# A change to a kernel

A Trainium2 kernel in Tile for eight cores. Each change is traced through the code before it is run; then its result is given, and at the end why.

## The inputs

From the reference program:

~~~python
D_MODEL = 2048
BATCH = 1
SEQ = 512
DEPTH = 1
GRID_W = 64
CTX_LEN = 256
MLA_HEADS = 8
MLA_NOPE = 128
MLA_ROPE = 64
MLA_V = 128
Q_LORA = 512
KV_LORA = 256
ROPE_THETA = 10000.0
Q_BLOCK = 128
ML_HEADS = 4
ML_QK = 128
ML_V = 256
ML_INNER = ML_HEADS * ML_V
ML_CONV = 3
CHUNK = 64
N_GATES = 4 * ML_HEADS
D_FF = 5632
FFN_CONV = 3
MIX_WIDTH = MLA_HEADS * MLA_V + ML_INNER
OFF_CKV = Q_LORA
OFF_KR = Q_LORA + KV_LORA
OFF_U = OFF_KR + MLA_ROPE
OFF_V = OFF_U + ML_INNER
OFF_O = OFF_V + ML_INNER
OFF_G = OFF_O + ML_INNER
IN_COLS = OFF_G + N_GATES
ALPHA = (2.0 * DEPTH) ** 0.25
BETA = (8.0 * DEPTH) ** -0.25
EPS = 1e-6
N_MOD = 6
kernel_name = "hybrid_mla_mlstm_convffn_dit"
~~~

The reference program's inputs, by name, type and shape, before any split over the cores:

~~~text
x: bfloat16 [1, 512, 2048]
c: bfloat16 [1, 2048]
ctx: bfloat16 [1, 256, 2048]
c_ctx: bfloat16 [2048]
w_ada: bfloat16 [1, 2048, 12288]
b_ada: bfloat16 [1, 12288]
w_in: bfloat16 [1, 2048, 3920]
g_q: bfloat16 [1, 512]
w_uq: bfloat16 [1, 512, 1536]
g_kv: bfloat16 [1, 256]
w_ukv: bfloat16 [1, 256, 2048]
ml_conv_w: bfloat16 [1, 3, 1024]
ml_conv_b: bfloat16 [1, 1024]
w_mq: bfloat16 [1, 4, 256, 128]
w_mk: bfloat16 [1, 4, 256, 128]
b_gate: bfloat16 [1, 16]
g_hn: bfloat16 [1, 4, 256]
w_out: bfloat16 [1, 2048, 2048]
ln1_g: bfloat16 [1, 2048]
ln1_b: bfloat16 [1, 2048]
w_up: bfloat16 [1, 2048, 11264]
ffn_conv_w: bfloat16 [1, 3, 5632]
ffn_conv_b: bfloat16 [1, 5632]
w_down: bfloat16 [1, 5632, 2048]
ln2_g: bfloat16 [1, 2048]
ln2_b: bfloat16 [1, 2048]
~~~

## The kernel

This version passes the check below. Parts that the changes do not touch are left out, as marked.

~~~python
from contextlib import ExitStack
import numpy as np
import concourse.bass as bass
import concourse.tile as tile
from concourse import mybir
F32 = mybir.dt.float32
BF = mybir.dt.bfloat16
HF = mybir.dt.float16
ACTF = mybir.ActivationFunctionType
ALU = mybir.AluOpType
AX = mybir.AxisListType
ALL = ("core_a", "core_b", "hbm")
GROUPS = [list(range(8))]
ALPHA = 2.0 ** 0.25
EPS = 1e-6
OFF_U, OFF_V, OFF_O, OFF_G = 832, 1856, 2880, 3904
DFF = 5632
FC = 704
def input_shard_spec():
    return {
        "w_uq": (None, None, ALL),
        "w_ukv": (None, None, ALL),
# ... lines 23 to 42 left out
    tab = np.zeros((128, 3 * 512 + 256), np.float16)
# ... lines 44 to 51 left out
def kernel(tc: tile.TileContext, ins: dict, outs: list) -> None:
    nc = tc.nc
    V, S, P, T, Y = nc.vector, nc.scalar, nc.gpsimd, nc.tensor, nc.sync
    pid = Y.partition_id()
# ... lines 56 to 60 left out
    def bc(ap, shape):
        return ap.broadcast_to(shape)
    es = ExitStack()
    with es:
        pw = es.enter_context(tc.sbuf_pool(name="pw", bufs=1))
        ps = es.enter_context(tc.psum_pool(name="ps", bufs=3))
        def big(name, dt=F32):
            return ps.tile([128, 1024 if dt == F32 else 2048], dt, name=name, tag="b", bufs=2)
        def small(name, dt=F32):
            return ps.tile([128, 512 if dt == F32 else 1024], dt, name=name, tag="s", bufs=4)
        def exchange(name, out, in_, **kw):
            with tc.collective(replica_groups=GROUPS, shared_outs=[out], sems=1, stream=name) as cc:
                inc = cc.remote_dma_broadcast_einops(out, in_, remote_sem=cc.sems[0], **kw)
                cc.wait_inc(cc.sems[0], inc, acquire=[out])
        def gather(name, out, in_):
            exchange(name, out, in_, repeat="R p f -> S p R f")
        def scatter(name, out, in_):
            exchange(name, out, in_, rearrange="R p S f -> S p R f")
        def table_set(name, users):
            ld = S.preload_act_table_set(name)
            tc.keep_in_program_order(ld)
            return ld
        csr = pw.tile([128, 2, 16], BF, name="csr")
        cst = pw.tile([128, 2, 16], F32, name="cst")
        cs = pw.tile([128, 16, 2], HF, name="cs")
        tab = pw.tile([128, 1792], HF, name="tab")
        identf = pw.tile([128, 128], F32, name="identf")
        jf = pw.tile([128, 128], F32, name="jf")
        ntri = pw.tile([128, 2, 128], F32, name="ntri")
        onesf = pw.tile([128, 128], F32, name="onesf")
        idl = pw.tile([128, 128], BF, name="idl")
        idh = pw.tile([128, 128], HF, name="idh")
        ida = pw.tile([128, 128], HF, name="ida")
        onesb = pw.tile([128, 3, 128], HF, name="onesb")
        va = pw.tile([96, 128], BF, name="va")
        vb = pw.tile([128, 128], BF, name="vb")
        ve = pw.tile([10, 128], BF, name="ve")
        VE = pw.tile([128, 10], F32, name="VE")
        VA = pw.tile([128, 96], F32, name="VA")
        VB = pw.tile([128, 128], F32, name="VB")
        wout = pw.tile([128, 2, 2048], BF, name="wout")
        xo = pw.tile([128, 2, 16, 32], HF, name="xo")
        dupm, swpm = tab[:, 1536:1664], tab[:, 1664:1792]
        pbs = ExitStack()
        pb = pbs.enter_context(tc.sbuf_pool(name="pb", bufs=1, side="right"))
        def after(dma, inst):
            tc.add_manual_dep(dma.ins, inst.ins.name, mybir.DependencyInfo(mybir.DependencyClass.Sync, mybir.DependencyReason.DATA), reason="paced load")
        paced = []
        def paced_load(out, in_, dep=None):
            d = Y.dma_start(out=out, in_=in_)
            if dep is not None:
                after(d, dep)
            if len(paced) >= 3:
                after(d, paced[-3])
            paced.append(d)
        order = ExitStack()
        ET = mybir.EngineType
        order.enter_context(tc.manual_schedule(engines={ET.PE, ET.DVE, ET.Activation, ET.SP}))
        lat_off = Y.snap(pid * 128 + (pid // 7) * 2896)
        Y.dma_start(out=csr[:, 0, :], in_=ins["c"][0].rearrange("(p k) -> p k", p=128))
        Y.dma_start(out=csr[:, 1, :], in_=ins["c_ctx"][:].rearrange("(p k) -> p k", p=128))
        S.dma_start(out=va[:], in_=ins["b_ada"][0].rearrange("(r c) -> r c", c=128))
        S.preload_act_table_set("silu_and_others")
        S.dma_start(out=ve[0:3, :], in_=ins["ml_conv_w"][0])
        S.dma_start(out=ve[3:4, :], in_=ins["ml_conv_b"][:])
        S.dma_start(out=ve[4:8, :], in_=ins["g_q"][0].rearrange("(r c) -> r c", c=128))
        S.dma_start(out=ve[8:10, :], in_=ins["g_kv"][0].rearrange("(r c) -> r c", c=128))
        bg16 = pb.tile([128, 16], BF, name="bg16")
        S.dma_start(out=bg16[:], in_=bc(ins["b_gate"][0:1, :], [128, 16]))
        xn = pw.tile([128, 6, 2048], BF, name="xn", tag="A")
        xns = [xn[:, t, :] for t in range(6)]
        def load_x(t):
            src = ins["x"][0, t * 128:(t + 1) * 128, :] if t < 4 else ins["ctx"][0, (t - 4) * 128:(t - 3) * 128, :]
            return Y.dma_start(out=xn[:, t, :], in_=src)
        wada = ins["w_ada"][0].rearrange("(p k) n -> p k n", k=16)
        ada1 = [pw.tile([128, 12, 512], BF, name="ada1", tag="C"), pw.tile([128, 4, 512], BF, name="ada1b", tag="C2")]
        win = ins["w_in"][0].rearrange("(k p) n -> p k n", p=128)
        wz = pw.tile([128, 16, 512], BF, name="wz", tag="D")
        w_lat, w_u, w_o, w_v = (wz[:, :, 128 * i:128 * i + 128] for i in range(4))
        wq_r = pb.tile([128, 4, 192], BF, name="wq_r", tag="t15", bufs=2)
        wkv = pb.tile([128, 2, 256], BF, name="wkv")
        wmq = pb.tile([128, 2, 128], BF, name="wmq")
        wmk = pb.tile([128, 2, 128], BF, name="wmk")
# ... lines 144 to 160 left out
        def diag_select(t, pattern, cm, op, fill, base=0):
            P.affine_select(t, t, pattern=pattern, compare_op=op, fill=fill, base=base, channel_multiplier=cm)
# ... lines 163 to 177 left out
        sel33 = pb.tile([33, 2, 128], F32, name="sel33")
# ... lines 179 to 181 left out
        GP = pb.tile([128, 6, 33], F32, name="GP")
        P.memset(GP[:], 0.0)
        epsT = pb.tile([128, 1], F32, name="epsT")
# ... lines 185 to 188 left out
        ub = pb.tile([128, 772], HF, name="ub", tag="s3", bufs=4)
        V.memset(ub[:], 0.0)
        v1 = pb.tile([128, 6, 130], HF, name="v1")
        V.memset(v1[:, :, 128:130], 1.0)
        xT = pw.tile([128, 16, 768], HF, name="xT", tag="B")
        def trans(t):
            for g in range(2):
                tp = ps.tile([128, 8, 128], BF, name="tp", tag="s", bufs=4)
                for k in range(8):
                    T.transpose(tp[:, k, :], xns[t][:, (8 * g + k) * 128:(8 * g + k + 1) * 128], idl[:])
                if g == 0:
                    S.copy(xT[:, 0:8, t * 128:(t + 1) * 128], tp[:])
                else:
                    V.tensor_copy(xT[:, 8:16, t * 128:(t + 1) * 128], tp[:])
        trans(0)
        tv = ps.tile([128, 1024], BF, name="tv", tag="s", bufs=4)
        T.transpose(tv[:, 0:96], va[:], idl[0:96, 0:96])
        V.tensor_copy(VA[:], tv[:, 0:96])
        tv2 = ps.tile([128, 1024], BF, name="tv2", tag="s", bufs=4)
        T.transpose(tv2[:, 0:10], ve[:], idl[0:10, 0:10])
        V.tensor_copy(VE[:], tv2[:, 0:10])
        mps = [ps.tile([128, 2, 512], F32, name=f"mp{i}", tag="b", bufs=2) for i in range(2)]
# ... lines 211 to 213 left out
        ms = pb.tile([128, 8], F32, name="ms")
        mg = pb.tile([128, 8, 8], F32, name="mg")
# ... lines 216 to 220 left out
        mod1 = pb.tile([128, 32, 2], F32, name="mod1")
# ... lines 222 to 224 left out
        hT = xT
        for h in range(2):
            P.tensor_copy(xo[:, h], xT[:, :, bass.ds(pid_p * 32 + h * 256, 32)])
        def modulate(e, k, a, b, c):
            if e is S:
                S.activation(hT[:, k, a:b], xT[:, k, a:b], ACTF.Identity, scale=mod1[:, 16 + k, c:c + 1], bias=mod1[:, k, c:c + 1])
            else:
                e.tensor_scalar(hT[:, k, a:b], xT[:, k, a:b], mod1[:, 16 + k, c:c + 1], mod1[:, k, c:c + 1], ALU.mult, ALU.add)
# ... lines 233 to 236 left out
        def proj(name, w):
            za, zb = small(name + "a"), small(name + "b")
            for k in range(16):
                T.matmul(za[:], w[:, k, :], hT[:, k, 0:512], start=(k == 0), stop=(k == 15))
            for k in range(16):
                T.matmul(zb[:, 0:256], w[:, k, :], hT[:, k, 512:768], start=(k == 0), stop=(k == 15))
            return za, zb
        a2a = pw.tile([128, 16, 768], BF, name="a2a", tag="A")
        a2b = pw.tile([128, 16, 256], BF, name="a2b", tag="R", bufs=2)
        def load_a2a(h, dep):
            paced_load(a2a[:, 4 * h:4 * h + 4, :], wada[:, 4 * h:4 * h + 4, bass.ds(pid * 1024 + 4096, 768)], dep)
        load_a2a(0, dl[3])
        bg4 = pb.tile([128, 4], F32, name="bg4")
        V.tensor_copy(bg4[:].unsqueeze(2), bg16[:].rearrange("p (g h) -> p g h", h=4)[:, :, bass.ds(mh_v, 1)])
        lat = pb.tile([128, 768], HF, name="lat", tag="t15", bufs=2)
        latg = pw.tile([128, 8, 768], HF, name="latg", tag="X", bufs=2)
        za, zb = proj("zl", w_lat)
        V.tensor_copy(lat[:, 0:512], za[:])
        gather("lat", latg[:, :, 0:512], lat[:, 0:512])
        lat_done = S.copy(lat[:, 512:768], zb[:, 0:256])
        gather("latc", latg[:, :, 512:768], lat[:, 512:768])
        after(Y.dma_start(out=wq_r[:], in_=ins["w_uq"][0].rearrange("(k p) n -> p k n", p=128)), lat_done)
        Y.dma_start(out=wkv[:], in_=ins["w_ukv"][0].rearrange("(k p) n -> p k n", p=128))
        Y.dma_start(out=tab[:], in_=tab_d[:])
        Y.dma_start(out=wmq[:], in_=ins["w_mq"][0, 0].rearrange("(c p) n -> p c n", p=128))
        Y.dma_start(out=wmk[:], in_=ins["w_mk"][0, 0].rearrange("(c p) n -> p c n", p=128))
        load_a2a(1, None)
        paced_load(w_v, win[:, :, bass.ds(pid * 128 + OFF_V, 128)])
        za, zb = proj("zu", w_u)
        S.copy(ub[:, 1:513], za[:])
        ub_done = S.copy(ub[:, 515:771], zb[:, 0:256])
        u1 = pb.tile([128, 770], F32, name="u1", tag="s3", bufs=4)
        us = pb.tile([128, 770], HF, name="us")
        V.tensor_scalar(u1[:], ub[:, 1:771], VE[:, 1:2], VE[:, 3:4], ALU.mult, ALU.add)
        ue = pb.tile([128, 770], F32, name="ue", tag="s3", bufs=4)
        wq = pb.tile([128, 4, 256], HF, name="wq")
        for k in range(4):
            gq = VE[:, 4 + k:5 + k]
            P.tensor_scalar(wq[:, k, 0:192], wq_r[:, k, :], gq, None, ALU.mult)
            sv = wq_r[:, k, 128:192].rearrange("p (g h f) -> p g h f", g=2, h=2)
            dv = wq[:, k, 192:256].rearrange("p (g h f) -> p g h f", g=2, h=2)
            P.tensor_scalar(dv, sv[:, :, ::-1, :], gq, None, ALU.mult)
        wkh = pb.tile([128, 2, 256], HF, name="wkh")
        for k in range(2):
            P.tensor_scalar(wkh[:, k, :], wkv[:, k, :], VE[:, 8 + k:9 + k], None, ALU.mult)
        zo = small("zo")
        def o_proj(b):
            for k in range(16):
                T.matmul(zo[:, b * 128:(b + 1) * 128], hT[:, k, b * 128:(b + 1) * 128], w_o[:, k, :], start=(k == 0), stop=(k == 15))
        o_proj(0)
        zg = small("zg")
        zgv = zg[:, 0:24].rearrange("p (j g) -> p g j", g=4)
        gsel = idh[:, 112:128].rearrange("p (g h) -> p g h", h=4)[:, :, bass.ds(mh_t, 1)].rearrange("p g o -> p (g o)")
        for j, c in enumerate((4, 5, 0, 1, 2, 3)):
            T.matmul(zg[:, 4 * j:4 * j + 4], latg[:, 7, c * 128:(c + 1) * 128], gsel, start=True, stop=True)
        gs = pb.tile([128, 4, 6], F32, name="gs")
# ... lines 293 to 300 left out
        la = pb.tile([128, 2, 6], F32, name="la")
        lf = pb.tile([128, 2, 6], F32, name="lf")
        lc = pb.tile([128, 2, 6], F32, name="lc")
# ... lines 304 to 309 left out
        for d in range(2):
            V.tensor_tensor_scan(lc[:, d, :], onesf[:, 0:6], lf[:, d, :], 0.0, ALU.mult, ALU.add)
        Bp = small("Bp")
        Bv = Bp[:, 0:12].rearrange("p (d j) -> p d j", d=2)
        for d in range(2):
            T.matmul(Bv[:, d, :], ntri[:, d, :], lf[:, d, :], start=True, stop=False)
            T.matmul(Bv[:, d, :], onesf[:], lc[:, d, :], start=False, stop=True)
        sqk = pb.tile([128, 2, 768], HF, name="sqk", tag="s3", bufs=4)
        V.tensor_tensor(sqk[:], latg[:, 4:6, :], latg[:, 4:6, :], ALU.mult)
        V.tensor_scalar(ue[:], ue[:], 1e30, 1.0, ALU.min, ALU.add)
        so = pb.tile([128, 4, 128], HF, name="so")
        sof = so[:].rearrange("p b d -> p (b d)")
        S.activation(ue[:], ue[:], ACTF.Ln)
        ueh = pb.tile([128, 770], HF, name="ueh", tag="t15", bufs=2)
        S.activation(ueh[:], ue[:], ACTF.Exp, scale=-1.0)
        S.copy(sof, zo[:])
        Gn = pb.tile([128, 2, 6], F32, name="Gn")
        V.tensor_tensor(Gn[:], ig, Bv, ALU.subtract)
        gr = small("gr")
        T.matmul(gr[:, 0:6], jf[:], Gn[:, 1, :], start=True, stop=True)
        V.tensor_copy(GP[:, :, 0], Gn[:, 0, :])
        Bs = pb.tile([128, 2, 6], F32, name="Bs")
        V.tensor_copy(Bs[:], Bv)
        V.tensor_copy(GP[:, :, 32], gr[:, 0:6])
        sqq = pb.tile([128, 4, 512], HF, name="sqq", tag="PT")
        V.tensor_tensor(sqq[:], latg[:, 0:4, 0:512], latg[:, 0:4, 0:512], ALU.mult)
        rp = big("rp")
        for j in range(6):
            T.matmul(rp[0:33, j * 128:(j + 1) * 128], GP[:, j, :], identf[:], start=True, stop=True)
        rk = big("rk")
        for a, b in ((0, 512), (512, 768)):
# ... lines 341 to 343 left out
        ug = pw.tile([128, 8, 770], HF, name="ug", tag="X", bufs=2)
# ... lines 345 to 348 left out
        Y.dma_start(out=vb[92:93, :], in_=ins["g_hn"][0])
# ... lines 350 to 353 left out
        Y.dma_start(out=vb[79:82, 0:64], in_=ins["ffn_conv_w"][0, :, 640:704])
        Y.dma_start(out=vb[82:87, :], in_=ins["ffn_conv_b"][0, 0:640].rearrange("(r c) -> r c", c=128))
        Y.dma_start(out=vb[87:88, 0:64], in_=ins["ffn_conv_b"][:, 640:704])
        paced_load(wout[:, 0, :], ins["w_out"][0, bass.ds(pid * 128, 128), :])
        paced_load(wout[:, 1, :], ins["w_out"][0, bass.ds(pid * 128 + 1024, 128), :])
        Mr = pw.tile([128, 768], F32, name="Mr", tag="C2")[0:33]
        V.tensor_tensor_scan(Mr[:], bc(onesf[0:33, 0:1], [33, 768]), rp[0:33, 0:768], 0.0, ALU.mult, ALU.max)
        rkv = pb.tile([128, 768], F32, name="rkv", tag="s3", bufs=4)
        S.activation(rkv[:], rk[:, 0:768], ACTF.Ln, bias=epsT[:, 0:1])
        rkb = pb.tile([128, 768], HF, name="rkb", tag="t15", bufs=2)
        S.activation(rkb[:], rkv[:], ACTF.Exp, scale=-0.5)
        zvs = {}
        def v_mm(c):
            if c % 3 == 0:
                zvs[c // 3] = small("zv")
            zv = zvs[c // 3]
            for k in range(16):
                T.matmul(zv[:, c % 3 * 128:c % 3 * 128 + 128], hT[:, k, c * 128:(c + 1) * 128], w_v[:, k, :], start=(k == 0), stop=(k == 15))
            if c % 3 == 2:
                S.copy(v1[:, c - 2:c + 1, 0:128], zv[:, 0:384].rearrange("p (c d) -> p c d", d=128))
        v_mm(0)
        v_mm(1)
        ckn = pb.tile([128, 2, 768], HF, name="ckn", tag="s3", bufs=4)
        V.tensor_tensor(ckn[:], latg[:, 4:6, :], bc(rkb[:].unsqueeze(1), [128, 2, 768]), ALU.mult)
        Wf = pw.tile([128, 6144], HF, name="Wf", tag="C")
        Wv = Wf[:].rearrange("p (c d t) -> p c d t", c=6, d=2)
        Mn = pb.tile([33, 512], F32, name="Mn", tag="s3", bufs=4)
# ... lines 381 to 384 left out
        def gcol(c, d):
            j = (c + 2) % 6 if d == 0 else 5 - c
            return Gn[:, d, j:j + 1]
        def decay_weights(h):
            b0, hs = 2 * h, h * 256
            Mb = ps.tile([128, 2, 256], F32, name="Mb", tag="s", bufs=4)
            for d in range(2):
                T.matmul(Mb[:, d, :], sel33[:, d, :], Mx[d][:, hs:hs + 256], start=True, stop=True)
            Dt = pb.tile([128, 2, 2, 128], F32, name="Dt", tag="s3", bufs=4)
            for d in range(2):
                gv = Gn[:, 0, 2 + b0:4 + b0] if d == 0 else Gn[:, 1, 4 - b0:6 - b0][:, ::-1]
                V.tensor_tensor(Dt[:, d], Mb[:, d, :].rearrange("p (c t) -> p c t", c=2), bc(gv.unsqueeze(2), [128, 2, 128]), ALU.subtract)
                sg = 1 if d == 0 else -1
                P.affine_select(Dt[:, d], Dt[:, d], pattern=[[0, 2], [sg, 128]], compare_op=ALU.is_ge, fill=1e9, base=0, channel_multiplier=-sg)
            for c in (4, 5):
                for d in range(2):
                    S.activation(Wv[:, c, d, hs:hs + 256], Mb[:, d, :], ACTF.Exp, scale=-1.0, bias=gcol(c, d))
            return Mb, Dt
        def decay_weights_b(h, Mb, Dt):
            b0, hs = 2 * h, h * 256
            for c in range(4):
                d, a, b = (0, 0, 256) if c < b0 else (0, 128, 256) if c == b0 else (1, 0, 128) if c == b0 + 1 else (1, 0, 256)
                S.activation(Wv[:, c, d, hs + a:hs + b], Mb[:, d, a:b], ACTF.Exp, scale=-1.0, bias=gcol(c, d))
            for d in range(2):
                o = b0 * 1152 + d * 512
                dst = Wf[:, o:o + 1152 + 128]
                for i in range(2):
                    S.activation(dst[:, i * 1152:i * 1152 + 128], Dt[:, d, i, :], ACTF.Exp, scale=-1.0)
        def decay_scores(h):
            b0, hs = 2 * h, h * 256
            qks = {}
            for c0 in (4, 0, 2):
                qk = ps.tile([128, 2, 256], F32, name="qk", tag="s", bufs=4)
                for i in range(2):
                    T.matmul(qk[:, i, :], mk[:, (c0 + i) * 128:(c0 + i + 1) * 128], mq[:, hs:hs + 256], start=True, stop=True)
                if c0 == 4:
                    w = Wv[:, 4:6, :, hs:hs + 256]
                    V.tensor_tensor(w, w, bc(qk[:].unsqueeze(2), [128, 2, 2, 256]), ALU.mult)
                elif c0 == b0:
                    for c, d, a, b in ((0, 0, 0, 256), (1, 1, 0, 256), (1, 0, 128, 256), (0, 1, 0, 128)):
                        w = Wv[:, c0 + c, d, hs + a:hs + b]
                        V.tensor_tensor(w, w, qk[:, c, a:b], ALU.mult)
                else:
                    w = Wv[:, c0:c0 + 2, 0 if c0 < b0 else 1, hs:hs + 256]
                    V.tensor_tensor(w, w, qk[:], ALU.mult)
        dw0 = decay_weights(0)
        v_mm(2)
        qpa, qpb = small("qpa"), small("qpb")
        for j, qp in enumerate((qpa, qpb)):
            for k in range(4):
                T.matmul(qp[:], wq[:, k, j * 128:(j + 1) * 128], latg[:, k, 0:512], start=(k == 0), stop=(k == 3))
        qn = pb.tile([128, 512], HF, name="qn")
        qr = pb.tile([128, 512], HF, name="qr")
        V.tensor_copy(qn[:], qpa[:])
        V.tensor_tensor(qr[:], qpb[:], tab[:, 1024:1536], ALU.mult)
        PT = pb.tile([128, 6, 512], HF, name="PT", tag="PT")
        aT = pb.tile([128, 512], HF, name="aT")
        mixT = pb.tile([128, 512], HF, name="mixT")
        hmx = pb.tile([128, 4, 128], F32, name="hmx")
        probs = {}
        def scores(q):
            sp = ps.tile([128, 2, 512], F32, name="sp", tag="b", bufs=2)
            for h in range(2):
                T.matmul(sp[:, h, 0:384], qn[:, q * 128:(q + 1) * 128], kn[:, h * 384:(h + 1) * 384], start=True, stop=False)
                T.matmul(sp[:, h, 0:384], qr[:, q * 128:(q + 1) * 128], kr[:, h * 384:(h + 1) * 384], start=False, stop=True)
            mx = pb.tile([128, 4], F32, name="mx", tag="mx", bufs=4)
            V.tensor_reduce(mx[:, 0:1], sp[:, :, 0:384], AX.XY, ALU.max)
            V.scalar_tensor_tensor(mx[:, 1:2], mx[:, 0:1], -1.0, sc[:, q:q + 1], ALU.mult, ALU.mult)
            pr = pb.tile([128, 768], HF, name="pr", tag="pr", bufs=2)
            S.activation(pr[:].rearrange("p (h n) -> p h n", h=2), sp[:, :, 0:384], ACTF.Exp, scale=sc[:, q:q + 1], bias=mx[:, 1:2], accum_out=mx[:, 2:3])
            probs[q] = (pr, mx)
        def prob_t(q):
            pr, mx = probs[q]
            V.reciprocal(mx[:, 3:4], mx[:, 2:3])
            dg = pb.tile([128, 128], HF, name="dg", tag="dg", bufs=4)
            V.tensor_scalar(dg[:], idh[:], mx[:, 3:4], None, ALU.mult)
            for g in range(2):
                tp = small("ptp")
                for i in range(3):
                    c = 3 * g + i
                    T.matmul(tp[:, i * 128:(i + 1) * 128], pr[:, c * 128:(c + 1) * 128], dg[:], start=True, stop=True)
                dst = PT[:, 3 * g:3 * g + 3, q * 128:(q + 1) * 128]
                srcv = tp[:, 0:384].rearrange("p (c n) -> p c n", c=3)
                if g == 0:
                    V.tensor_copy(dst, srcv)
                else:
                    S.copy(dst, srcv)
        def mla_out(h):
            ap_ = small("ap")
            for c in range(6):
                T.matmul(ap_[:, 0:256], av[:, c, :], PT[:, c, h * 256:(h + 1) * 256], start=(c == 0), stop=(c == 5))
            S.copy(aT[:, h * 256:(h + 1) * 256], ap_[:, 0:256])
        def mlstm_half(h):
            st = pb.tile([128, 2, 2], F32, name="st", tag="st", bufs=2)
            for i in range(2):
                b = 2 * h + i
                npt = ps.tile([128, 2, 256], F32, name="npt", tag="s", bufs=4)
                for d in range(2):
                    cl = [4, 5] + (list(range(0, b + 1)) if d == 0 else list(range(b, 4)))
                    for n, c in enumerate(cl):
                        T.matmul(npt[:, d, 0:129], Wv[:, c, d, b * 128:(b + 1) * 128], v1[:, c, 0:129], start=(n == 0), stop=(n == len(cl) - 1))
                rr = pb.tile([128, 2], F32, name="rr", tag="rr", bufs=2)
                S.activation(rr[:].unsqueeze(2), npt[:, :, 128:129], ACTF.Abs)
                V.tensor_tensor(rr[:], rr[:], ec[:, b, :], ALU.max)
                V.reciprocal(rr[:], rr[:])
                h1 = pb.tile([128, 128], F32, name="h1", tag="h1", bufs=2)
                V.tensor_scalar(h1[:], npt[:, 0, 0:128], rr[:, 0:1], None, ALU.mult)
                V.scalar_tensor_tensor(hmx[:, b, :], npt[:, 1, 0:128], rr[:, 1:2], h1[:], ALU.mult, ALU.add, accum_out=st[:, i, 0:1])
                S.activation(h1[:], hmx[:, b, :], ACTF.Square, accum_out=st[:, i, 1:2])
            sg = pb.tile([128, 8, 4], F32, name="sg", tag="sg", bufs=2)
            gather(f"stat{h}", sg[:], st[:].rearrange("p b s -> p (b s)"))
            return sg
        def head_norm(h, sg):
            pm = pb.tile([128, 2, 2], F32, name="pm", tag="pm", bufs=2)
            mr = pb.tile([128, 3, 2], F32, name="mr", tag="mr", bufs=2)
            V.tensor_tensor(pm[:].rearrange("p b s -> p (b s)").unsqueeze(1), sg[:, bass.ds(mh_v * 2, 1), :], sg[:, bass.ds(mh_v * 2 + 1, 1), :], ALU.add)
            V.tensor_scalar(pm[:], pm[:], 1.0 / 256, None, ALU.mult)
            V.tensor_tensor(mr[:, 0, :], pm[:, :, 0], pm[:, :, 0], ALU.mult)
            V.tensor_tensor(mr[:, 1, :], pm[:, :, 1], mr[:, 0, :], ALU.subtract)
            V.tensor_scalar(mr[:, 1, :], mr[:, 1, :], 0.0, EPS, ALU.max, ALU.add)
            S.activation(mr[:, 1, :], mr[:, 1, :], ACTF.Ln)
            S.activation(mr[:, 2, :], mr[:, 1, :], ACTF.Exp, scale=-0.5)
            tps = small("tps", HF)
            for i in range(2):
                b = 2 * h + i
                hn = pb.tile([128, 128], HF, name="hn", tag="hn", bufs=2)
                first = V.tensor_scalar(hn[:], hmx[:, b, :], pm[:, i, 0:1], mr[:, 2, i:i + 1], ALU.subtract, ALU.mult)
                V.tensor_tensor(hn[:], hn[:], so[:, b, :], ALU.mult)
                T.transpose(tps[:, i * 128:(i + 1) * 128], hn[:], idh[:])
            S.mul(mixT[:, h * 256:(h + 1) * 256], tps[:, 0:256], ghn[:, 0:1])
            return first
        def out_half(h):
            hs = slice(h * 256, (h + 1) * 256)
            snd = pw.tile([128, 2, 8, 8, 32], BF, name=f"snd{h}", tag="X", bufs=2)
            rcv = pw.tile([128, 2, 8, 256], BF, name=f"rcv{h}", tag="R", bufs=2)
            for g in range(8):
                for j in range(2):
                    d = j * 8 + g
                    yp = small("yp")
                    T.matmul(yp[:, 0:256], wout[:, 0, d * 128:(d + 1) * 128], aT[:, hs], start=True, stop=False)
                    T.matmul(yp[:, 0:256], wout[:, 1, d * 128:(d + 1) * 128], mixT[:, hs], start=False, stop=True)
                    src = yp[:, 0:256].rearrange("p (s t) -> p s t", s=8)
                    if j == 0:
                        S.mul(snd[:, j, :, g, :], src, gate1[:, d:d + 1])
                    else:
                        V.tensor_scalar(snd[:, j, :, g, :], src, gate1[:, d:d + 1], None, ALU.mult)
            for j in range(2):
                scatter(f"rs1{h}{j}", rcv[:, j], snd[:, j].rearrange("p s k t -> p s (k t)"))
            return rcv
        pl = es.enter_context(tc.sbuf_pool(name="pl", bufs=1))
        def layer_norm(nm, rcv, resid, n):
            w = 16 * n
            r = small(nm + "r")
            parts = [rcv[:, j] for j in range(2)] if len(rcv.shape) == 4 else [rcv]
            pn = 16 // len(parts)
            for j, part in enumerate(parts):
                o = r[:, j * pn * n:(j + 1) * pn * n]
                T.matmul(o, ida[:], resid[:, j * pn:(j + 1) * pn, :], start=True, stop=False)
                for i in range(8):
                    T.matmul(o, idh[:], part[:, i, :], start=False, stop=(i == 7))
            r16 = pl.tile([128, 16, n], HF, name=nm + "r16", tag="r16", bufs=2)
            sq = pl.tile([128, 16, n], BF, name=nm + "sq", tag="sq", bufs=1)
            rv = r[:, 0:w].rearrange("p (k t) -> p k t", k=16)
            S.copy(r16[:], rv)
            V.tensor_tensor(sq[:], r16[:], r16[:], ALU.mult)
            sp = small(nm + "s")
            for j, src in ((0, r16), (1, sq)):
                for k in range(16):
                    T.matmul(sp[:, j * n:(j + 1) * n], onesb[:, 1, :], src[:, k, :], start=(k == 0), stop=(k == 15))
            m = pl.tile([128, 2, n], F32, name=nm + "m", tag="m", bufs=2)
            mh = pl.tile([128, 2, n], HF, name=nm + "mh", tag="mh", bufs=2)
            V.tensor_copy(mh[:, 0, :], sp[:, 0:n])
            S.activation(m[:, 0, :], sp[:, 0:n], ACTF.Square)
            V.tensor_tensor(m[:, 1, :], sp[:, n:2 * n], m[:, 0, :], ALU.subtract)
            V.tensor_scalar(m[:, 1, :], m[:, 1, :], 0.0, EPS, ALU.max, ALU.add)
            S.activation(m[:, 1, :], m[:, 1, :], ACTF.Ln)
            S.activation(mh[:, 1, :], m[:, 1, :], ACTF.Exp, scale=-0.5)
            V.tensor_tensor(r16[:], r16[:], bc(mh[:, 0:1, :], [128, 16, n]), ALU.subtract)
            V.tensor_tensor(r16[:], r16[:], bc(mh[:, 1:2, :], [128, 16, n]), ALU.mult)
            return r16
        def affine(out, r, g, b, n=32, paired=False):
            if paired:
                ov = out[:].rearrange("p (i s) t -> p s i t", i=2)
            else:
                ov = out[:].rearrange("p (s i) t -> p s i t", i=2)
            rv = r[:].rearrange("p (s i) t -> p s i t", i=2)
            gv = bc(g.rearrange("p (s i) -> p s i", i=2).unsqueeze(3), [128, 8, 2, n])
            bv = bc(b.rearrange("p (s i) -> p s i", i=2).unsqueeze(3), [128, 8, 2, n])
            V.tensor_tensor(ov[:, 0:7], rv[:, 0:7], gv[:, 0:7], ALU.mult)
            for k in (14, 15):
                S.activation(ov[:, 7, k - 14, :], r[:, k, :], ACTF.Identity, scale=g[:, k:k + 1], bias=b[:, k:k + 1])
            V.tensor_tensor(ov[:, 0:7], ov[:, 0:7], bv[:, 0:7], ALU.add)
        x1h = pl.tile([128, 2, 16, 32], HF, name="x1h")
        def ln1_half(h, rcv):
            n1 = layer_norm(f"a{h}", rcv, xo[:, h], 32)
            h2 = pl.tile([128, 16, 32], HF, name="h2", tag="h2", bufs=2)
            affine(h2, n1, lnA[:], lnB[:])
            t1 = pl.tile([128, 16, 32], HF, name="t1", tag="t1", bufs=1)
            P.tensor_tensor(t1[:], n1[:], bc(VB[:, 0:16].unsqueeze(2), [128, 16, 32]), ALU.mult)
            h2g = pw.tile([128, 8, 512], HF, name=f"h2g{h}", tag="X", bufs=2)
            gather(f"ag{h}", h2g[:], h2[:].rearrange("p k t -> p (k t)"))
            P.tensor_tensor(x1h[:, h], t1[:], bc(VB[:, 16:32].unsqueeze(2), [128, 16, 32]), ALU.add)
            return h2g[:].rearrange("p r (k t) -> p r k t", k=16)
        mqk = small("mqk")
        for c in range(2):
            T.matmul(mqk[:], wmq[:, c, :], ug[:, bass.ds(mh_t * 2 + c, 1), 0:512].rearrange("p o n -> p (o n)"), start=(c == 0), stop=(c == 1))
        mq = pb.tile([128, 512], HF, name="mq")
        S.mul(mq[:], mqk[:], 128.0 ** -0.5)
# ... lines 593 to 596 left out
        mk = pb.tile([128, 768], HF, name="mk")
# ... lines 598 to 600 left out
        kpa, kpb = small("kpa"), small("kpb")
        for kp, a, b in ((kpa, 0, 512), (kpb, 512, 768)):
            for k in range(2):
                T.matmul(kp[:, 0:b - a], wkh[:, k, 0:128], ckn[:, k, a:b], start=(k == 0), stop=(k == 1))
        kn = pb.tile([128, 768], HF, name="kn")
        V.tensor_copy(kn[:, 0:512], kpa[:])
        V.tensor_copy(kn[:, 512:768], kpb[:, 0:256])
        av = pb.tile([128, 6, 128], HF, name="av")
        for g in range(2):
            vps = small("vps")
            for i in range(3):
                c = 3 * g + i
                for k in range(2):
                    T.matmul(vps[:, i * 128:(i + 1) * 128], ckn[:, k, c * 128:(c + 1) * 128], wkh[:, k, 128:256], start=(k == 0), stop=(k == 1))
            S.copy(av[:, 3 * g:3 * g + 3, :].rearrange("p c d -> p (c d)"), vps[:, 0:384])
        kr = pb.tile([128, 768], HF, name="kr")
        ka = small("ka")
        T.matmul(ka[:], dupm, latg[:, 6, 0:512], start=True, stop=True)
        kb = small("kb")
        T.matmul(kb[:], swpm, latg[:, 6, 0:512], start=True, stop=True)
        k1 = pb.tile([128, 512], F32, name="k1", tag="s3", bufs=4)
        k2 = pb.tile([128, 512], F32, name="k2", tag="s3", bufs=4)
        V.tensor_tensor(k1[:], ka[:], tab[:, 0:512], ALU.mult)
        V.tensor_tensor(k2[:], kb[:], tab[:, 512:1024], ALU.mult)
        P.tensor_tensor(kr[:, 0:512], k1[:], k2[:], ALU.add)
        kc = small("kc")
        T.matmul(kc[:, 0:256], dupm, latg[:, 6, 512:768], start=True, stop=True)
        V.tensor_copy(kr[:, 512:768], kc[:, 0:256])
        rq = small("rq")
        for t in range(4):
            for k in range(4):
                T.matmul(rq[:, t:t + 1], sqq[:, k, t * 128:(t + 1) * 128], onesb[:, 0, 0:1], start=(k == 0), stop=(k == 3))
        sc = pb.tile([128, 4], F32, name="sc")
        S.activation(sc[:], rq[:, 0:4], ACTF.Ln, scale=1.0 / 512, bias=epsT[:, 0:1])
        S.activation(sc[:], sc[:], ACTF.Exp, scale=-0.5)
        V.tensor_scalar(sc[:], sc[:], 192.0 ** -0.5, None, ALU.mult)
        decay_scores(0)
        for c in range(3, 6):
            v_mm(c)
        ecp = small("ecp")
        ecv = ecp[:, 0:8].rearrange("p (b d) -> p b d", d=2)
        for b in range(4):
            T.matmul(ecv[:, b, :], Mn[:, b * 128:(b + 1) * 128], identf[0:33, 0:33:32], start=True, stop=True)
        ec = pb.tile([128, 4, 2], F32, name="ec")
        V.tensor_tensor(ec[:, :, 0], ecv[:, :, 0], Bs[:, 0, 2:6], ALU.add)
        V.tensor_tensor(ec[:, :, 1], ecv[:, :, 1], Bs[:, 1, 2:6][:, ::-1], ALU.add)
        S.activation(ec[:], ec[:], ACTF.Exp, scale=-1.0)
        scores(0)
        scores(1)
        sg0 = mlstm_half(0)
        tv3 = ps.tile([128, 1024], BF, name="tv3", tag="s", bufs=4)
        T.transpose(tv3[:, 0:128], vb[:], idl[:])
        V.tensor_copy(VB[:], tv3[:, 0:128])
        mp2 = small("mp2")
# ... lines 655 to 658 left out
        ms2 = pb.tile([128, 8], F32, name="ms2")
        mg2 = pb.tile([128, 8, 8], F32, name="mg2")
        ms2_done = V.tensor_copy(ms2[:], mp2[:, 0:8])
        gather("mod2", mg2[:], ms2[:])
        dw1 = decay_weights(1)
        decay_weights_b(1, *dw1)
# ... lines 665 to 667 left out
        scores(2)
        oe = pb.tile([128, 512], F32, name="oe", tag="s3", bufs=4)
        S.activation(oe[:], sof, ACTF.Exp, scale=-1.0)
        V.tensor_scalar(oe[:], oe[:], 1e30, 1.0, ALU.min, ALU.add)
        S.activation(oe[:], oe[:], ACTF.Ln)
        S.activation(sof, oe[:], ACTF.Exp, scale=-1.0)
        decay_scores(1)
        scores(3)
        mod2 = pw.tile([128, 64], F32, name="mod2")
        V.tensor_tensor(mod2[:], mg2[:].rearrange("p r i -> p (r i)"), VA[:, 32:96], ALU.add)
        gate1, gate2 = mod2[:, 0:16], mod2[:, 48:64]
        lnA = pw.tile([128, 16], F32, name="lnA")
        lnB = pw.tile([128, 16], F32, name="lnB")
# ... lines 681 to 684 left out
        ghn = pw.tile([128, 1], F32, name="ghn")
# ... lines 686 to 688 left out
        wg = pw.tile([128, 16, FC], BF, name="wg", tag="B")
        wu = pw.tile([128, 16, FC], BF, name="wu", tag="D")
        wd = pw.tile([128, 6, 2048], BF, name="wd", tag="A")
        def load_up(f0, f1, dep=None):
            for w, off in ((wg, 0), (wu, DFF)):
                for q in range(2):
                    paced_load(w[:, q * 8:q * 8 + 8, f0:f1], wup[:, q * 8:q * 8 + 8, bass.ds(pid * FC + off + f0, f1 - f0)], dep)
                    dep = None
        load_up(0, 256, norm0)
        rcv0 = out_half(0)
        prob_t(2)
        sg1 = mlstm_half(1)
        prob_t(3)
        mla_out(1)
        h2v0 = ln1_half(0, rcv0)
        head_norm(1, sg1)
        rcv1 = out_half(1)
        order.close()
        pe_order = ExitStack()
        pe_order.enter_context(tc.manual_schedule(engines={ET.PE, ET.SP, ET.Activation}))
        pbs.close()
        pe = es.enter_context(tc.sbuf_pool(name="pe", bufs=1, side="right", reuse_waits="tile"))
        wc = pw.tile([128, 16, 128], BF, name="wc", tag="C")
        act = pe.tile([128, 6, 512], BF, name="act")
        P.memset(act[64:128, 5, :], 0.0)
        gb = pe.tile([128, 6, 514], HF, name="gb")
        P.memset(gb[:, :, 0:514:513], 0.0)
        usv = pe.tile([128, 6], F32, name="usv")
        def cv(i, f):
            j = 64 + 5 * i + f if f < 5 else 79 + i
            return j
        load_up(256, 512)
        load_up(512, 704)
        h2v = [h2v0, None]
        V.memset(wd[64:128, 5, :], 0.0)
        for h in range(2):
            for f in range(6):
# ... lines 726 to 740 left out
                c1 = pe.tile([128, 257], F32, name="c1", tag="c1", bufs=2)
# ... lines 742 to 746 left out
                sl = pe.tile([128, 257], F32, name="sl", tag="sl", bufs=2)
# ... lines 748 to 754 left out
                if h == 0 and f == 1:
                    h2v[1] = ln1_half(1, rcv1)
                    V.tensor_copy(wc[:, :, 0:64], wg[:, :, 640:704])
                    V.tensor_copy(wc[:, :, 64:128], wu[:, :, 640:704])
                if h == 0 and f >= 1:
                    q = f - 1
                    paced_load(wd[:, q, :], ins["w_down"][0, q * 128:(q + 1) * 128, :], first_gate)
                    if f == 5:
                        paced_load(wd[0:64, 5, :], ins["w_down"][0, 640:704, :])
        table_set("natural_log_exp_and_others", None)
        class DownPiece:
            def __init__(self, nm, tok, n):
                self.nm, self.tok, self.n = nm, tok, n
                self.snd = pw.tile([128, 8, 16, n], BF, name=f"sd{nm}", tag="X", bufs=2)
                self.rcv = pw.tile([128, 8, 16 * n], BF, name=f"rd{nm}", tag="R", bufs=2)
            def run(self, g0, g1):
                n = self.n
                N = 8 * n
                per = 512 // N
                for g in range(g0, g1):
                    yp = ps.tile([128, per, N], F32, name="fp", tag="s", bufs=4)
# ... lines 776 to 788 left out
        def final_norm(nm, rcv, resid, n):
            n2 = layer_norm(nm, rcv, resid, n)
            ot = pe.tile([128, 16, n], BF, name=nm + "ot", tag="ot", bufs=2)
            affine(ot, n2, VB[:, 32:48], VB[:, 48:64], n, paired=(n == 16))
            return ot
        def emit_out(nm, ot, n, first):
            a = 32 // n
            cols = 512 // a
            fp = ps.tile([128, 1024], BF, name=nm + "fp", tag="s", bufs=4)
# ... lines 798 to 804 left out
            fin = pe.tile([128, cols], BF, name=nm + "fin", tag="fin", bufs=2)
            V.tensor_copy(fin[:, 0:cols // 2], fp[:, 0:cols // 2])
            S.copy(fin[:, cols // 2:cols], fp[:, cols // 2:cols])
            fing = pe.tile([128, 8, cols], BF, name=nm + "fing", tag="fing", bufs=2)
# ... lines 809 to 828 left out
~~~

## The check

Each version is built for the chip and then run in the instruction-level simulator with its race detector on. The run must end, and the outputs must be finite and agree with the reference within bounds. A version can fail by a data race, a semaphore race, a deadlock, NaN or inf, wrong values, a read of memory that it has not written, or a refusal by the build. The simulator fills memory that was never written with NaN and refuses most reads of bytes that still belong to an earlier tile. Tile gives a tile its slot at its first write; tiles of one tag take their slots in the order in which the code first writes them, while other ready work may be reordered; a deadlock over slots is found when the kernel is built.

## Change 1, to the kernel above

~~~diff
--- before.py
+++ after.py
@@ -255,13 +255,13 @@
         gather("lat", latg[:, :, 0:512], lat[:, 0:512])
         lat_done = S.copy(lat[:, 512:768], zb[:, 0:256])
         gather("latc", latg[:, :, 512:768], lat[:, 512:768])
-        after(Y.dma_start(out=wq_r[:], in_=ins["w_uq"][0].rearrange("(k p) n -> p k n", p=128)), lat_done)
+        paced_load(w_v, win[:, :, bass.ds(pid * 128 + OFF_V, 128)], lat_done)
+        Y.dma_start(out=wq_r[:], in_=ins["w_uq"][0].rearrange("(k p) n -> p k n", p=128))
         Y.dma_start(out=wkv[:], in_=ins["w_ukv"][0].rearrange("(k p) n -> p k n", p=128))
         Y.dma_start(out=tab[:], in_=tab_d[:])
         Y.dma_start(out=wmq[:], in_=ins["w_mq"][0, 0].rearrange("(c p) n -> p c n", p=128))
         Y.dma_start(out=wmk[:], in_=ins["w_mk"][0, 0].rearrange("(c p) n -> p c n", p=128))
         load_a2a(1, None)
-        paced_load(w_v, win[:, :, bass.ds(pid * 128 + OFF_V, 128)])
         za, zb = proj("zu", w_u)
         S.copy(ub[:, 1:513], za[:])
         ub_done = S.copy(ub[:, 515:771], zb[:, 0:256])
@@ -279,6 +279,15 @@
         wkh = pb.tile([128, 2, 256], HF, name="wkh")
         for k in range(2):
             P.tensor_scalar(wkh[:, k, :], wkv[:, k, :], VE[:, 8 + k:9 + k], None, ALU.mult)
+        zvs = {}
+        def v_mm(c):
+            if c % 3 == 0:
+                zvs[c // 3] = small("zv")
+            zv = zvs[c // 3]
+            for k in range(16):
+                T.matmul(zv[:, c % 3 * 128:c % 3 * 128 + 128], hT[:, k, c * 128:(c + 1) * 128], w_v[:, k, :], start=(k == 0), stop=(k == 15))
+            if c % 3 == 2:
+                S.copy(v1[:, c - 2:c + 1, 0:128], zv[:, 0:384].rearrange("p (c d) -> p c d", d=128))
         zo = small("zo")
         def o_proj(b):
             for k in range(16):
@@ -314,6 +323,7 @@
         for d in range(2):
             T.matmul(Bv[:, d, :], ntri[:, d, :], lf[:, d, :], start=True, stop=False)
             T.matmul(Bv[:, d, :], onesf[:], lc[:, d, :], start=False, stop=True)
+        v_mm(0)
         sqk = pb.tile([128, 2, 768], HF, name="sqk", tag="s3", bufs=4)
         V.tensor_tensor(sqk[:], latg[:, 4:6, :], latg[:, 4:6, :], ALU.mult)
         V.tensor_scalar(ue[:], ue[:], 1e30, 1.0, ALU.min, ALU.add)
@@ -331,8 +341,7 @@
         Bs = pb.tile([128, 2, 6], F32, name="Bs")
         V.tensor_copy(Bs[:], Bv)
         V.tensor_copy(GP[:, :, 32], gr[:, 0:6])
-        sqq = pb.tile([128, 4, 512], HF, name="sqq", tag="PT")
-        V.tensor_tensor(sqq[:], latg[:, 0:4, 0:512], latg[:, 0:4, 0:512], ALU.mult)
+        v_mm(1)
         rp = big("rp")
         for j in range(6):
             T.matmul(rp[0:33, j * 128:(j + 1) * 128], GP[:, j, :], identf[:], start=True, stop=True)
@@ -362,17 +371,7 @@
         S.activation(rkv[:], rk[:, 0:768], ACTF.Ln, bias=epsT[:, 0:1])
         rkb = pb.tile([128, 768], HF, name="rkb", tag="t15", bufs=2)
         S.activation(rkb[:], rkv[:], ACTF.Exp, scale=-0.5)
-        zvs = {}
-        def v_mm(c):
-            if c % 3 == 0:
-                zvs[c // 3] = small("zv")
-            zv = zvs[c // 3]
-            for k in range(16):
-                T.matmul(zv[:, c % 3 * 128:c % 3 * 128 + 128], hT[:, k, c * 128:(c + 1) * 128], w_v[:, k, :], start=(k == 0), stop=(k == 15))
-            if c % 3 == 2:
-                S.copy(v1[:, c - 2:c + 1, 0:128], zv[:, 0:384].rearrange("p (c d) -> p c d", d=128))
-        v_mm(0)
-        v_mm(1)
+        v_mm(2)
         ckn = pb.tile([128, 2, 768], HF, name="ckn", tag="s3", bufs=4)
         V.tensor_tensor(ckn[:], latg[:, 4:6, :], bc(rkb[:].unsqueeze(1), [128, 2, 768]), ALU.mult)
         Wf = pw.tile([128, 6144], HF, name="Wf", tag="C")
@@ -428,16 +427,8 @@
                     w = Wv[:, c0:c0 + 2, 0 if c0 < b0 else 1, hs:hs + 256]
                     V.tensor_tensor(w, w, qk[:], ALU.mult)
         dw0 = decay_weights(0)
-        v_mm(2)
-        qpa, qpb = small("qpa"), small("qpb")
-        for j, qp in enumerate((qpa, qpb)):
-            for k in range(4):
-                T.matmul(qp[:], wq[:, k, j * 128:(j + 1) * 128], latg[:, k, 0:512], start=(k == 0), stop=(k == 3))
-        qn = pb.tile([128, 512], HF, name="qn")
-        qr = pb.tile([128, 512], HF, name="qr")
-        V.tensor_copy(qn[:], qpa[:])
-        V.tensor_tensor(qr[:], qpb[:], tab[:, 1024:1536], ALU.mult)
-        PT = pb.tile([128, 6, 512], HF, name="PT", tag="PT")
+        for c in range(3, 6):
+            v_mm(c)
         aT = pb.tile([128, 512], HF, name="aT")
         mixT = pb.tile([128, 512], HF, name="mixT")
         hmx = pb.tile([128, 4, 128], F32, name="hmx")
@@ -532,6 +523,7 @@
                 scatter(f"rs1{h}{j}", rcv[:, j], snd[:, j].rearrange("p s k t -> p s (k t)"))
             return rcv
         pl = es.enter_context(tc.sbuf_pool(name="pl", bufs=1))
+        last_r16 = [None]
         def layer_norm(nm, rcv, resid, n):
             w = 16 * n
             r = small(nm + "r")
@@ -545,7 +537,7 @@
             r16 = pl.tile([128, 16, n], HF, name=nm + "r16", tag="r16", bufs=2)
             sq = pl.tile([128, 16, n], BF, name=nm + "sq", tag="sq", bufs=1)
             rv = r[:, 0:w].rearrange("p (k t) -> p k t", k=16)
-            S.copy(r16[:], rv)
+            last_r16[0] = S.copy(r16[:], rv)
             V.tensor_tensor(sq[:], r16[:], r16[:], ALU.mult)
             sp = small(nm + "s")
             for j, src in ((0, r16), (1, sq)):
@@ -585,6 +577,29 @@
             gather(f"ag{h}", h2g[:], h2[:].rearrange("p k t -> p (k t)"))
             P.tensor_tensor(x1h[:, h], t1[:], bc(VB[:, 16:32].unsqueeze(2), [128, 16, 32]), ALU.add)
             return h2g[:].rearrange("p r (k t) -> p r k t", k=16)
+        kr = pb.tile([128, 768], HF, name="kr")
+        ka = small("ka")
+        T.matmul(ka[:], dupm, latg[:, 6, 0:512], start=True, stop=True)
+        kb = small("kb")
+        T.matmul(kb[:], swpm, latg[:, 6, 0:512], start=True, stop=True)
+        k1 = pb.tile([128, 512], F32, name="k1", tag="s3", bufs=4)
+        k2 = pb.tile([128, 512], F32, name="k2", tag="s3", bufs=4)
+        V.tensor_tensor(k1[:], ka[:], tab[:, 0:512], ALU.mult)
+        V.tensor_tensor(k2[:], kb[:], tab[:, 512:1024], ALU.mult)
+        P.tensor_tensor(kr[:, 0:512], k1[:], k2[:], ALU.add)
+        kc = small("kc")
+        T.matmul(kc[:, 0:256], dupm, latg[:, 6, 512:768], start=True, stop=True)
+        V.tensor_copy(kr[:, 512:768], kc[:, 0:256])
+        qpa, qpb = small("qpa"), small("qpb")
+        for j, qp in enumerate((qpa, qpb)):
+            for k in range(4):
+                T.matmul(qp[:], wq[:, k, j * 128:(j + 1) * 128], latg[:, k, 0:512], start=(k == 0), stop=(k == 3))
+        qn = pb.tile([128, 512], HF, name="qn")
+        qr = pb.tile([128, 512], HF, name="qr")
+        V.tensor_copy(qn[:], qpa[:])
+        V.tensor_tensor(qr[:], qpb[:], tab[:, 1024:1536], ALU.mult)
+        sqq = pb.tile([128, 4, 512], HF, name="sqq", tag="PT")
+        V.tensor_tensor(sqq[:], latg[:, 0:4, 0:512], latg[:, 0:4, 0:512], ALU.mult)
         mqk = small("mqk")
         for c in range(2):
             T.matmul(mqk[:], wmq[:, c, :], ug[:, bass.ds(mh_t * 2 + c, 1), 0:512].rearrange("p o n -> p (o n)"), start=(c == 0), stop=(c == 1))
@@ -603,8 +618,24 @@
             for k in range(2):
                 T.matmul(kp[:, 0:b - a], wkh[:, k, 0:128], ckn[:, k, a:b], start=(k == 0), stop=(k == 1))
         kn = pb.tile([128, 768], HF, name="kn")
-        V.tensor_copy(kn[:, 0:512], kpa[:])
-        V.tensor_copy(kn[:, 512:768], kpb[:, 0:256])
+        S.copy(kn[:, 0:512], kpa[:])
+        S.copy(kn[:, 512:768], kpb[:, 0:256])
+        rq = small("rq")
+        for t in range(4):
+            for k in range(4):
+                T.matmul(rq[:, t:t + 1], sqq[:, k, t * 128:(t + 1) * 128], onesb[:, 0, 0:1], start=(k == 0), stop=(k == 3))
+        sc = pb.tile([128, 4], F32, name="sc")
+        S.activation(sc[:], rq[:, 0:4], ACTF.Ln, scale=1.0 / 512, bias=epsT[:, 0:1])
+        S.activation(sc[:], sc[:], ACTF.Exp, scale=-0.5)
+        V.tensor_scalar(sc[:], sc[:], 192.0 ** -0.5, None, ALU.mult)
+        ecp = small("ecp")
+        ecv = ecp[:, 0:8].rearrange("p (b d) -> p b d", d=2)
+        for b in range(4):
+            T.matmul(ecv[:, b, :], Mn[:, b * 128:(b + 1) * 128], identf[0:33, 0:33:32], start=True, stop=True)
+        ec = pb.tile([128, 4, 2], F32, name="ec")
+        V.tensor_tensor(ec[:, :, 0], ecv[:, :, 0], Bs[:, 0, 2:6], ALU.add)
+        V.tensor_tensor(ec[:, :, 1], ecv[:, :, 1], Bs[:, 1, 2:6][:, ::-1], ALU.add)
+        S.activation(ec[:], ec[:], ACTF.Exp, scale=-1.0)
         av = pb.tile([128, 6, 128], HF, name="av")
         for g in range(2):
             vps = small("vps")
@@ -613,44 +644,16 @@
                 for k in range(2):
                     T.matmul(vps[:, i * 128:(i + 1) * 128], ckn[:, k, c * 128:(c + 1) * 128], wkh[:, k, 128:256], start=(k == 0), stop=(k == 1))
             S.copy(av[:, 3 * g:3 * g + 3, :].rearrange("p c d -> p (c d)"), vps[:, 0:384])
-        kr = pb.tile([128, 768], HF, name="kr")
-        ka = small("ka")
-        T.matmul(ka[:], dupm, latg[:, 6, 0:512], start=True, stop=True)
-        kb = small("kb")
-        T.matmul(kb[:], swpm, latg[:, 6, 0:512], start=True, stop=True)
-        k1 = pb.tile([128, 512], F32, name="k1", tag="s3", bufs=4)
-        k2 = pb.tile([128, 512], F32, name="k2", tag="s3", bufs=4)
-        V.tensor_tensor(k1[:], ka[:], tab[:, 0:512], ALU.mult)
-        V.tensor_tensor(k2[:], kb[:], tab[:, 512:1024], ALU.mult)
-        P.tensor_tensor(kr[:, 0:512], k1[:], k2[:], ALU.add)
-        kc = small("kc")
-        T.matmul(kc[:, 0:256], dupm, latg[:, 6, 512:768], start=True, stop=True)
-        V.tensor_copy(kr[:, 512:768], kc[:, 0:256])
-        rq = small("rq")
-        for t in range(4):
-            for k in range(4):
-                T.matmul(rq[:, t:t + 1], sqq[:, k, t * 128:(t + 1) * 128], onesb[:, 0, 0:1], start=(k == 0), stop=(k == 3))
-        sc = pb.tile([128, 4], F32, name="sc")
-        S.activation(sc[:], rq[:, 0:4], ACTF.Ln, scale=1.0 / 512, bias=epsT[:, 0:1])
-        S.activation(sc[:], sc[:], ACTF.Exp, scale=-0.5)
-        V.tensor_scalar(sc[:], sc[:], 192.0 ** -0.5, None, ALU.mult)
         decay_scores(0)
-        for c in range(3, 6):
-            v_mm(c)
-        ecp = small("ecp")
-        ecv = ecp[:, 0:8].rearrange("p (b d) -> p b d", d=2)
-        for b in range(4):
-            T.matmul(ecv[:, b, :], Mn[:, b * 128:(b + 1) * 128], identf[0:33, 0:33:32], start=True, stop=True)
-        ec = pb.tile([128, 4, 2], F32, name="ec")
-        V.tensor_tensor(ec[:, :, 0], ecv[:, :, 0], Bs[:, 0, 2:6], ALU.add)
-        V.tensor_tensor(ec[:, :, 1], ecv[:, :, 1], Bs[:, 1, 2:6][:, ::-1], ALU.add)
-        S.activation(ec[:], ec[:], ACTF.Exp, scale=-1.0)
-        scores(0)
-        scores(1)
-        sg0 = mlstm_half(0)
+        oe = pb.tile([128, 512], F32, name="oe", tag="s3", bufs=4)
+        S.activation(oe[:], sof, ACTF.Exp, scale=-1.0)
+        V.tensor_scalar(oe[:], oe[:], 1e30, 1.0, ALU.min, ALU.add)
+        S.activation(oe[:], oe[:], ACTF.Ln)
+        S.activation(sof, oe[:], ACTF.Exp, scale=-1.0)
         tv3 = ps.tile([128, 1024], BF, name="tv3", tag="s", bufs=4)
         T.transpose(tv3[:, 0:128], vb[:], idl[:])
         V.tensor_copy(VB[:], tv3[:, 0:128])
+        sg0 = mlstm_half(0)
         mp2 = small("mp2")
         for i in range(8):
             for k in range(16):
@@ -660,19 +663,15 @@
         mg2 = pb.tile([128, 8, 8], F32, name="mg2")
         ms2_done = V.tensor_copy(ms2[:], mp2[:, 0:8])
         gather("mod2", mg2[:], ms2[:])
-        dw1 = decay_weights(1)
-        decay_weights_b(1, *dw1)
+        PT = pb.tile([128, 6, 512], HF, name="PT", tag="PT")
+        scores(0)
+        scores(1)
         prob_t(0)
         prob_t(1)
         mla_out(0)
-        scores(2)
-        oe = pb.tile([128, 512], F32, name="oe", tag="s3", bufs=4)
-        S.activation(oe[:], sof, ACTF.Exp, scale=-1.0)
-        V.tensor_scalar(oe[:], oe[:], 1e30, 1.0, ALU.min, ALU.add)
-        S.activation(oe[:], oe[:], ACTF.Ln)
-        S.activation(sof, oe[:], ACTF.Exp, scale=-1.0)
+        dw1 = decay_weights(1)
+        decay_weights_b(1, *dw1)
         decay_scores(1)
-        scores(3)
         mod2 = pw.tile([128, 64], F32, name="mod2")
         V.tensor_tensor(mod2[:], mg2[:].rearrange("p r i -> p (r i)"), VA[:, 32:96], ALU.add)
         gate1, gate2 = mod2[:, 0:16], mod2[:, 48:64]
@@ -696,16 +695,15 @@
                     dep = None
         load_up(0, 256, norm0)
         rcv0 = out_half(0)
+        sg1 = mlstm_half(1)
+        scores(2)
+        scores(3)
         prob_t(2)
-        sg1 = mlstm_half(1)
         prob_t(3)
         mla_out(1)
         h2v0 = ln1_half(0, rcv0)
         head_norm(1, sg1)
         rcv1 = out_half(1)
-        order.close()
-        pe_order = ExitStack()
-        pe_order.enter_context(tc.manual_schedule(engines={ET.PE, ET.SP, ET.Activation}))
         pbs.close()
         pe = es.enter_context(tc.sbuf_pool(name="pe", bufs=1, side="right", reuse_waits="tile"))
         wc = pw.tile([128, 16, 128], BF, name="wc", tag="C")
@@ -717,8 +715,7 @@
         def cv(i, f):
             j = 64 + 5 * i + f if f < 5 else 79 + i
             return j
-        load_up(256, 512)
-        load_up(512, 704)
+        load_up(256, 512, last_r16[0])
         h2v = [h2v0, None]
         V.memset(wd[64:128, 5, :], 0.0)
         for h in range(2):
@@ -753,7 +750,10 @@
                     V.tensor_tensor(act[0:n, f, 255:256], sl[0:n, 0:1], usv[0:n, f:f + 1], ALU.mult)
                     V.tensor_tensor(act[0:n, f, 256:512], sl[0:n, 1:257], up, ALU.mult)
                 if h == 0 and f == 1:
+                    load_up(512, 704, first_gate)
+                    table_set("natural_log_exp_and_others", None)
                     h2v[1] = ln1_half(1, rcv1)
+                if h == 0 and f == 3:
                     V.tensor_copy(wc[:, :, 0:64], wg[:, :, 640:704])
                     V.tensor_copy(wc[:, :, 64:128], wu[:, :, 640:704])
                 if h == 0 and f >= 1:
@@ -762,6 +762,9 @@
                     if f == 5:
                         paced_load(wd[0:64, 5, :], ins["w_down"][0, 640:704, :])
         table_set("natural_log_exp_and_others", None)
+        order.close()
+        pe_order = ExitStack()
+        pe_order.enter_context(tc.manual_schedule(engines={ET.PE, ET.SP}))
         class DownPiece:
             def __init__(self, nm, tok, n):
                 self.nm, self.tok, self.n = nm, tok, n
~~~

### Trace

1. The diff, hunk by hunk.
 - `w_v` load moves ahead of `wq_r` and takes the `lat_done` dependency. This touches the SP queue, the paced list and tag D.
 - `v_mm` is defined earlier. `v_mm(0)` goes after the `Bp` matmuls, `v_mm(1)` before `rp`, `v_mm(2)` after `rkb`, and `v_mm(3..5)` after `dw0`. PSUM tag "s", `v1`.
 - `sqq` moves later, after `qr`. Tag "PT", one slot.
 - `qpa/qpb/qn/qr` and the `ka/kb/k1/k2/kr/kc` block move to just before `mqk`. PSUM "s" and SBUF "s3" (4 slots each).
 - `kn` copies move to ScalarE. `rq/sc` and `ecp/ec` move before `av`.
 - `oe` moves before `mlstm_half(0)`. `scores(0..3)`, `PT` and `decay_weights(1)` are reordered.
 - `order.close()` moves after the up-projection loop. `last_r16` paces `load_up`, and a table load is added in the loop. The `wc` copies move to f == 3.

2. The `w_v` load. `paced_load(w_v, ..., lat_done)` waits for a ScalarE copy issued before it. `lat_done` needs `zb` of "zl" only, which uses `w_lat`, not `w_v`. `wq_r` follows on SP. Tag "t15" first writes remain `lat`, `wq_r`, `ueh`, `rkb`, and each slot's previous tile is read out before its reuse (`wq_r` by the `wq` products). No cycle arises here.

3. `v_mm(0)` and PSUM "s" around `Bp`. Live tiles at its first write are `zo`, possibly `zg`, and `Bp`. `lf` feeds the `Bp` matmuls and derives from `zg`; the lines between are left out. With `zo`, `Bp` and `zv` held, `gr` can use the slot of `zg` once the gates have been read. `zo` ends at `S.copy(sof, zo[:])`, whose ScalarE predecessors do not wait on `gr`. `v_mm(2)` ends with the `S.copy` that frees the first `zv`, and `v_mm(5)` frees the second. In both groups the three chains take disjoint columns 0, 128 and 256 one after another, so a later start clears only written-bits of finished chains. This closes.

4. Tag "PT". `sqq` is written after `qr` and read by the `rq` matmuls. `PT` is first written in `prob_t(0)`, after `rq`. The single slot passes over in order.

5. Tag "s3", `bufs=4`, is followed tile by tile at the moved `k1/k2`. First writes so far: `ub`, `u1`, `ue`, `sqk`, `rkv`, `ckn`, `Mn`, `Dt` of `decay_weights(0)`, then `k1`, `k2`. Question: which of these still have readers when `k2` is written?
 - `ckn`: read by `T.matmul(kp[:, 0:b - a], wkh[:, k, 0:128], ckn[:, k, a:b], ...)` and by the `vps` matmuls. Both come after the moved block.
 - `Mn`: read by `T.matmul(ecv[:, b, :], Mn[:, b * 128:(b + 1) * 128], ...)`, also after it.
 - `Dt`: read only by `decay_weights_b(0, ...)`. No printed line calls it for half 0. The printed lines from `dw0` up to `mqk` and the moved block contain no such call, and the diff adds none, so the call lies in a left-out line after `S.mul(mq[:], mqk[:], 128.0 ** -0.5)`.
 - `rkv`: last read by the `rkb` activation, so it is free.
 Three of the four slots are held. `k1` takes the fourth. `k2` finds none.

6. Could `k1` free its own slot? Its only reader is `P.tensor_tensor(kr[:, 0:512], k1[:], k2[:], ALU.add)`, which needs `k2`. It cannot.

7. Could another engine run on and release `ckn`, `Mn` or `Dt` while VectorE waits? The manual schedule `engines={ET.PE, ET.DVE, ET.Activation, ET.SP}` is still open here, so each of these engines keeps code order. VectorE stands at `V.tensor_tensor(k2[:], kb[:], tab[:, 512:1024], ALU.mult)`. PSUM "s" has four slots:
 - `Mb` of `dw0` is held: `decay_weights_b` reads `Mb[:, d, a:b]`.
 - `ka` is read by the `k1` product and is freed.
 - `kb` is held for the `k2` product.
 - `kc` is held for `V.tensor_copy(kr[:, 512:768], kc[:, 0:256])`, behind `k2` on VectorE.
 - `qpa` takes the last slot and is held for `V.tensor_copy(qn[:], qpa[:])`, also behind `k2`.
 `qpb` finds no slot, so TensorE stops at its first matmul.

8. The circle. TensorE never reaches `mqk`, nor the `kpa`, `vps` and `ecv` matmuls that would release `ckn` and `Mn`. ScalarE waits at `S.mul(mq[:], mqk[:], ...)`, so `decay_weights_b(0, ...)` behind it never reads `Dt` and `Mb`. `Dt` stays, `k2` stays without a slot, and VectorE never frees `kb`, `kc` and `qpa`. Even if the hidden call stood later than assumed, `Dt` would only live longer.

9. Comparison with the old order, to test the count. There `k1/k2` came after `av` and after the left-out lines around `mk`: `ckn` had been read out, and so had `Dt` if its call is among those lines, leaving at least two free slots. The four-slot count therefore agrees with the passing code, and the move alone takes them away.

10. Remaining places.
 - `S.copy(kn...)` reads PSUM and writes SBUF, which the Trainium skill allows for ScalarE.
 - `oe` comes after `ckn`, `Mn`, `k1` and `k2` are done in code order, and writes `sof` before `head_norm` reads `so`.
 - `last_r16[0]` is set by `ln1_half(0)` before `load_up(256, 512, ...)`.
 - `wg` columns 640 to 704 are loaded by `load_up(512, 704, first_gate)` at f == 1, before the `wc` copies at f == 3. `first_gate` is assigned in left-out lines.
 - No tile grows, so no new space question arises.

11. Weighing. The slot circle holds on every schedule that respects code order on VectorE, TensorE and ScalarE, and it depends on no timing. It should be met when the scheduler hands out slots at build time, before any value is computed. The forecast is a deadlock over the "s3" slots at `k2`, tied through PSUM "s" at `qpb`.

Verdict before the run: it deadlocks (chance of passing: 4 in 100).

### Result

The version deadlocked.

~~~text
concourse.bass_interp.DeadlockException: Deadlock detected!
Tile rcv1_1541 (needed by I-1607, InstRemoteDMABroadcastHostgenTriggerAnt from kernel.py::72) is waiting for a slot of tag 'R' of pool 'pw' (bufs=2); all of that tag's slots are held by a2b_437, rcv0_1269.
Tile k2_834 (needed by I-836, InstTensorTensor from kernel.py::588) is waiting for a slot of tag 's3' of pool 'pb' (bufs=4); all of that tag's slots are held by Dt_758, Mn_751, ckn_748, k1_833.
Tile qpb_842 (needed by I-847, InstMatmult from kernel.py::596) is waiting for a slot of tag 's' of pool 'ps' (bufs=4); all of that tag's slots are held by Mb_755, kb_831, kc_838, qpa_841.
If the tiles on a line above must be live at the same time, raise bufs= for their tag or give some of them another tag.
Core 0, ins I-837, InstTensorTensor from kernel.py::589 deadlocked waiting for instruction I-836, InstTensorTensor from kernel.py::588 to complete in instruction I-837
Core 0, ins I-840, InstTensorCopy from kernel.py::592 deadlocked waiting for instruction I-836, InstTensorTensor from kernel.py::588 to start in instruction I-840
Core 0, ins I-848, InstMatmult from kernel.py::596 deadlocked waiting for instruction I-847, InstMatmult from kernel.py::596 to start in instruction I-848
Core 0, ins I-849, InstMatmult from kernel.py::596 deadlocked waiting for instruction I-848, InstMatmult from kernel.py::596 to start in instruction I-849
Core 0, ins I-853, InstTensorCopy from kernel.py::599 deadlocked waiting for instruction I-840, InstTensorCopy from kernel.py::592 to start in instruction I-853
Core 0, ins I-854, InstTensorTensor from kernel.py::600 deadlocked waiting for instruction I-850, InstMatmult from kernel.py::596 to complete in instruction I-854
Core 0, ins I-854, InstTensorTensor from kernel.py::600 deadlocked waiting for instruction I-853, InstTensorCopy from kernel.py::599 to start in instruction I-854
[cut]
~~~

## Trying a fix

Steps 5 to 8 found it: k2_834 is the tile without an "s3" slot, held by Dt_758, Mn_751, ckn_748 and k1_833; qpb_842 stalls behind Mb_755, kb_831, kc_838 and qpa_841. The repair needs one slot elsewhere; "PT" is unused until the moved sqq.

~~~diff
--- before.py
+++ after.py
@@ -584,5 +584,5 @@
         T.matmul(kb[:], swpm, latg[:, 6, 0:512], start=True, stop=True)
         k1 = pb.tile([128, 512], F32, name="k1", tag="s3", bufs=4)
-        k2 = pb.tile([128, 512], F32, name="k2", tag="s3", bufs=4)
+        k2 = pb.tile([128, 512], F32, name="k2", tag="PT")
         V.tensor_tensor(k1[:], ka[:], tab[:, 0:512], ALU.mult)
         V.tensor_tensor(k2[:], kb[:], tab[:, 512:1024], ALU.mult)
~~~

k1 keeps the fourth "s3" slot and k2 takes the idle "PT" slot; the kr sum on GpSimd releases it before sqq, and the rq matmuls release sqq before PT. k2 needs 2048 bytes per partition against 6144 for PT, so no space is added. The rcv1 line should go once TensorE reads a2b. Remaining risk lies in the longer manual order over the up-projection loop and its left-out lines. Chance of passing: 82 in 100.

The patched version passed the check.

The pass confirms that one slot outside "s3" opens the circle and that the `rcv1` line was fallout; the patched version was not run on a chip. The patch cures the fault for the check. It adds one wait: `sqq` must now wait for the `kr` add. That "PT" is free before `sqq` was read from printed lines only. Moving the block back behind `av` is another place, untested here.

## Why change 1 failed

The deciding rule, which the message states, is that a tile waits until a slot of its tag is free. Under the manual schedule PE, DVE and Activation keep code order, so a reader that stands later on a stalled engine cannot release a slot. Before the change the block stood after `av`, where `ckn` had been read out, and likely `Dt` too, since its reader is in a left-out line.

On a chip. The build stops while the instructions are being ordered, so no program exists and nothing reaches a chip.

The trace in hindsight. The forecast was right, and steps 5 to 8 decided it. Step 5 says too much in one place: `Dt` is not read only by `decay_weights_b(0, ...)`, because `P.affine_select(Dt[:, d], Dt[:, d], ...)` in `decay_weights` reads it too, but earlier, so the last reader is as stated. Step 5 rested on an inference that the call of `decay_weights_b(0, ...)` is left out after `S.mul(mq[:], ...)`; that both `Dt` and `Mb` were still held supports it. Step 9 leans on the same unseen call. Step 3 leaves lines between `zg` and `lf` unseen, and step 10 leaves `first_gate` unseen; the patched version had no failure there. The trace did not foresee the "R" line for `rcv1`, which the patched version, with no change to that tag, shows to be no separate fault.

To carry over. When a block that writes tiles of a shared tag is moved earlier under a kept program order, list the holders of that tag at the new place and check that there are enough slots for the new tiles: a slot counts if it is free, or if its holder's last reader comes before the new write or can still run while the writer waits. Follow the stalled engine's PSUM tiles too, since they can stop the engine that would release the slots.
